# A change to a kernel

A Trainium2 kernel in raw Bass. Each change is traced through the code before it is run; then its result is given, and at the end why.

## The inputs

From the reference program:

~~~python
D_MODEL = 1024
BATCH = 1
SEQ = 1024
DEPTH = 1
GRID_W = 64
CTX_LEN = 256
RET_HEADS = 4
RET_DV = D_MODEL // (2 * RET_HEADS)
RET_DK = RET_DV // 2
HG_HEADS = 4
HG_DV = D_MODEL // (2 * HG_HEADS)
HG_DK = HG_DV
RET_QK_W = RET_HEADS * RET_DK
RET_V_W = RET_HEADS * RET_DV
HG_K_W = HG_HEADS * HG_DK
HG_V_W = HG_HEADS * HG_DV
PROJ_WIDTHS = (RET_QK_W, RET_QK_W, RET_V_W, RET_V_W, HG_K_W, HG_K_W, HG_K_W, HG_V_W, HG_V_W)
PROJ_W = sum(PROJ_WIDTHS)
CHUNK = 64
ROPE_BASE = 10000.0
EPS = 1e-6
N_EXPERTS = 32
TOP_K = 4
D_FF = D_MODEL
SWIGLU_LIMIT = 7.0
SWIGLU_ALPHA = 1.702
MOE_BLOCK = 128
kernel_name = "hybrid_retention_hgrn2_moe_dit"
_drawn_inputs = setup_inputs
def setup_inputs(seed: int = 0) -> dict:
    key = jax.random.key(seed)
    ks = jax.random.split(key, 20)
    f32 = jnp.float32
    sd = D_MODEL ** -0.5
    nrm = lambda k, s: jax.random.normal(k, s, f32)
    return {
        "x": nrm(ks[0], (BATCH, SEQ, D_MODEL)),
        "c": nrm(ks[1], (BATCH, D_MODEL)),
        "ctx": nrm(ks[2], (BATCH, CTX_LEN, D_MODEL)),
        "c_ctx": nrm(ks[3], (D_MODEL,)),
        "w_ada": nrm(ks[4], (DEPTH, D_MODEL, 6 * D_MODEL)) * sd,
        "b_ada": nrm(ks[5], (DEPTH, 6 * D_MODEL)) * 0.02,
        "norm_mix_w": 1.0 + 0.02 * nrm(ks[6], (DEPTH, D_MODEL)),
        "norm_ffn_w": 1.0 + 0.02 * nrm(ks[7], (DEPTH, D_MODEL)),
        "w_in": nrm(ks[8], (DEPTH, D_MODEL, PROJ_W)) * sd,
        "w_out": nrm(ks[9], (DEPTH, D_MODEL, D_MODEL)) * sd,
        "hg_lb": nrm(ks[10], (DEPTH + 1, 2, HG_K_W)) * 0.5,
        "hg_norm_w": 1.0 + 0.02 * nrm(ks[11], (DEPTH, HG_DV)),
        "router_w": nrm(ks[12], (DEPTH, D_MODEL, N_EXPERTS)) * sd,
        "router_b": nrm(ks[13], (DEPTH, N_EXPERTS)) * 0.01,
        "w1": nrm(ks[14], (DEPTH, N_EXPERTS, D_MODEL, 2 * D_FF)) * sd,
        "b1": nrm(ks[15], (DEPTH, N_EXPERTS, 2 * D_FF)) * 0.02,
        "w2": nrm(ks[16], (DEPTH, N_EXPERTS, D_FF, D_MODEL)) * (D_FF ** -0.5),
        "b2": nrm(ks[17], (DEPTH, N_EXPERTS, D_MODEL)) * 0.02,
        "norm_final_w": 1.0 + 0.02 * nrm(ks[18], (D_MODEL,)),
    }
def setup_inputs(seed=0):
    import zlib
    import numpy as np
    out = dict(_drawn_inputs(seed))
    spreads = {}
    factors = {'hg_lb': 2.714,
     'hg_norm_w': 2.982,
     'router_b': 2.855,
     'b1': 6.587,
     'b2': 8.0,
     'norm_final_w': 2.874}
    for name, (base, spread) in spreads.items():
        noise = np.random.default_rng([zlib.crc32(name.encode()), seed]).standard_normal(out[name].shape)
        drawn = base * np.exp(spread * noise) if base else spread * noise
        out[name] = jnp.asarray(drawn.astype(out[name].dtype))
    for name, factor in factors.items():
        out[name] = (out[name] * factor).astype(out[name].dtype)
    return out
~~~

## The kernel

This version passes the check below. Parts that the changes do not touch are left out, as marked.

~~~python
from contextlib import ExitStack
from itertools import accumulate
import numpy as np
import concourse.bass as bass
from concourse import mybir
F32 = mybir.dt.float32
F32R = mybir.dt.float32r
U32 = mybir.dt.uint32
I32 = mybir.dt.int32
ALU = mybir.AluOpType
ACT = mybir.ActivationFunctionType
AX = mybir.AxisListType
P = 128
D = 1024
KT = D // P
CTX, SEQ = 256, 1024
CT, LT = CTX // P, SEQ // P
NT = CT + LT
N = CTX + SEQ
HEADS = 4
# ... lines 21 to 23 left out
NE = 32
TOPK = 4
EPS = 1e-6
CAP = 256
LIMIT = 7.0
PARTS = SEQ // CAP
UNITS = NE + TOPK * SEQ // CAP
SLOTS = 4
WSLOT = 2048
PIECES, RING = 12, 4
SBUF_TOP = 229344
LEVELS = [64, 32, 16, 8, 4, 2, 1]
# ... lines 36 to 38 left out
def constants():
# ... lines 40 to 66 left out
    e, part = np.arange(NE)[:, None], CAP * np.arange(PARTS)[None]
# ... lines 68 to 78 left out
    def wait(self, n=None):
# ... lines 80 to 106 left out
def modulate(nc, m, dram, keep):
    with ExitStack() as ctx:
        t = Machine(nc, ctx).stage(keep)
        TURNS = 3
# ... lines 111 to 122 left out
        part = t.sb("part", [P, 2, 512])
# ... lines 124 to 150 left out
        ident = keep["ident"]
        block = ctx.enter_context(nc.Block())
        @block.sync
        def _(sp):
# ... lines 155 to 176 left out
        def _(act):
# ... lines 178 to 202 left out
        def _(v):
# ... lines 204 to 242 left out
            bias = cols[:, 0:16]
# ... lines 244 to 248 left out
        def _(pe):
# ... lines 250 to 257 left out
            def turn(i):
                pe.wait_ge(normed, i + 1)
                for b in range(2):
# ... lines 261 to 263 left out
                    for k in range(4):
                        tt = pe.transpose(tp[n % TURNS][:, k * P:(k + 1) * P], xt[:, i, (4 * b + k) * P:(4 * b + k + 1) * P], ident[:])
# ... lines 266 to 282 left out
            for j in range(16):
                tt = pe.transpose(pa[:, 2 * j:2 * j + 2], adar[0:2, j // 4, j % 4 * P:(j % 4 + 1) * P], ident[0:2, 0:2])
# ... lines 285 to 292 left out
def hgrn2(nc, m, dram, keep):
    with ExitStack() as ctx:
        t = Machine(nc, ctx).stage(keep)
        HT = LT // 2
        HALF_TILE = LEVELS[0]
        HN = HT * P
        NL = len(LEVELS)
# ... lines 300 to 306 left out
        slots, slots_r, uT, ulo, uhi, ident = keep["slots"], keep["slots_r"], keep["uT"], keep["uT_r"], keep["uhi"], keep["ident"]
        AN = CTX + HN
        at = lambda name, size, offset, dt=F32R: nc.alloc_sbuf_tensor_at(name, [P, size], dt, offset=offset)
        STEP = P + 1
# ... lines 311 to 321 left out
        kdec = [t.sb(f"h_kdec{d}", [P, N]) for d in range(2)]
        ktok0 = t.sb("h_ktok", [P, NT, P])
        ktok = [ktok0[:], kdec[0][:].rearrange("p (i n) -> p i n", n=P)]
# ... lines 325 to 347 left out
        bound = t.sb("h_bound", [P, HEADS, 2, 3])
# ... lines 349 to 369 left out
        tb = [t.ps("h_tb"), po]
        ups = ps + tb
        names = """const_in dve power_set bounds u_high u_low vw_high vw_low v_done v_copied val_in cw_high cw_low z_done z_copied z_sig logf
        q_done q_sig q_ready gw_high gw_low g_done g_copied g_in g_tanh g_sig gate_part gate_ready
        cumulated ahead_set middles keys_ready exped totals dec_ready turned ktok_ready u_done states lev_sum lev_sub lev_exp lev_mul lev_ready s_done
        picked st_ready o_done squared mean_ready root_ready o_ready early_high early_low rows_done rows_taken""".split()
        S = {x: t.sem("h_" + x) for x in names}
# ... lines 377 to 382 left out
        def chunk_used(e, n):
            h, i = divmod(n, 3)
            sem, count = (("z_done", 6 * h + 3), ("z_done", 6 * h + 6), ("q_done", 2 * h + 2))[i]
            e.wait_ge(S[sem], count)
        def values_out(e):
            for i in range(4):
                e.wait_ge(v_out[i], 16 * ((NT - i + 3) // 4))
# ... lines 390 to 395 stand in the diff
            if GROUPS <= n < GROUPS + LT:
                e.wait_ge(S["g_copied"], LT + n - GROUPS + 1)
                return
            h, i = divmod(n if n < GROUPS else n - LT, GROUPS)
            if i < 6:
                e.wait_ge(S["z_copied"], 6 * h + i + 1)
            else:
                e.wait_ge(S["q_ready"], 2 * h + i - 5)
        def key_pieces(h, d):
            return (keyA[d][:], slice(0, AN)), (keyB[h % 2][d][:], slice(AN, N))
        def cum_pieces(h):
            return (cumA[:], slice(0, AN)), (cumB[h % 2][:], slice(AN, N))
        def ahead_pieces(h):
            return tuple((x[:].rearrange("p (i n) -> p i n", n=STEP), part) for x, part in ((aheadA, slice(0, AN)), (aheadB[h % 2], slice(AN, N))))
# ... lines 410 to 413 left out
        def latent_ahead(h, half):
            x = ahead_pieces(h)[half][0]
            return x[:, :, 0:P] if half else x[:, CT:, 0:P]
        def tiles(x):
            return x.rearrange("p (i n) -> p i n", n=P)
        def gate_tanh(h):
            return last_sig[:] if h == HEADS - 1 else kdec[1][:, 0:SEQ]
# ... lines 421 to 425 left out
        def _(sp):
# ... lines 427 to 499 left out
        def _(pe):
            def values(x, which):
                tok = slice(x * P, (x + 1) * P)
                out = ps[x % 4]
                if which[0] == 0:
# ... lines 505 to 507 left out
                for n in which:
# ... lines 509 to 517 left out
            def turned_products(h, i, chunk, a, z):
# ... lines 519 to 524 left out
                out = pj[n % 2][:, 0:z - a]
                for k in range(KT):
                    pe.matmul(out, hi[:, k, :], uhi[:, k, a:z], start=(k == 0), stop=False)
                    pe.matmul(out, lo[:, k, :], uhi[:, k, a:z], start=False, stop=False)
# ... lines 529 to 535 stand in the diff
            def queries(h, j):
                turned_products(h, 6 + j, 2, CTX + j * 512, CTX + (j + 1) * 512).then_inc(S["q_done"], 1)
            def output_gates(x):
                pair, i = divmod(x, LT)
                if pair:
                    group_read(pe, x - 2)
                elif x < 4:
# ... lines 543 to 555 left out
            def early_rows(x):
                if x < 2:
                    pe.wait_ge(S["q_ready"], 2 * HEADS - 1 + x)
# ... lines 559 to 568 left out
                    mm = pe.matmul(out[:], ulo[:, k, tok], early_hi[half][:, c], start=False, stop=(k == KT - 1))
                mm.then_inc(S["rows_done"], 1)
            def turn_keys(h, n):
                d, g = divmod(n, 3)
# ... lines 573 to 593 stand in the diff
                    mm.then_inc(S["u_done"], 1)
            def scores(h, j):
                half, i = divmod(j, HT)
                out = ps[j % 4]
                if j >= 4:
                    pe.wait_ge(S["picked"], 2 * (LT * h + j - 3))
                elif j == 0:
                    pe.wait_ge(S["states"], 2 * (LT + 1) * h + LT + 1)
                elif j == 3:
                    pe.wait_ge(S["states"], 2 * (LT + 1) * (h + 1))
                if i == 0:
                    pe.wait_ge(S["lev_ready"], 2 * h + half + 1)
                pe.matmul(out[:, 0:P], wk[:, NL, i * P:(i + 1) * P], q[:, j * P:(j + 1) * P], start=True, stop=True)
# ... lines 607 to 616 left out
            def output(h, j):
                n = LT * h + j
                if j == 0:
                    pe.wait_ge(S["dec_ready"], 6 * h + 6)
                    pe.wait_ge(S["states"], 2 * (LT + 1) * (h + 1))
                pe.wait_ge(S["picked"], 2 * n + 1)
                pe.wait_ge(S["st_ready"], n + 1)
                if j == HT:
                    pe.wait_ge(S["o_ready"], LT * h + HT)
                at = slice((j % HT) * P, (j % HT + 1) * P)
# ... lines 627 to 639 left out
            for i in range(6):
                gates_of_keys(0, i)
            for x in range(FIRST_ROWS, NT - 2):
                values(x, (0, 1, 2))
            queries(0, 0)
            queries(0, 1)
            for x in range(NT - 2, NT):
                values(x, (0, 1, 2))
            for n in range(6):
                output_gates(n)
# ... lines 650 to 681 stand in the diff
                    queries(h + 1, 1)
# ... lines 683 to 694 stand in the diff
        @block.scalar
        def _(act):
            def high_rows(x):
# ... lines 698 to 700 left out
                act.activation(uhi[:, :, tok], uT[:, :, tok], ACT.Copy).then_inc(S["u_high"], 1)
            def high_values(half):
                act.wait_ge(keep["hv_w_in"][half], 16)
                act.activation(vhi[half][:], slots[2 + half][:], ACT.Copy).then_inc(S["vw_high"], 1)
            def high_chunk(n):
                act.wait_ge(w_in[n % 2], 16 * (n // 2 + 1))
                act.activation(Whi[n % 2], W[n % 2], ACT.Copy).then_inc(S["cw_high"], 1)
            def high_gates(pair):
                act.wait_ge(gw_in[pair], 16)
                act.activation(g_hi[pair][:], g_raw[pair][:], ACT.Copy).then_inc(S["gw_high"], 1)
            def high_early(half):
                act.wait_ge(keep["p_w_in"][half], 16)
                act.wait_ge(S["u_done"], 6 * HEADS)
                act.activation(early_hi[half][:], slots[half][:], ACT.Copy).then_inc(S["early_high"], 1)
            def value(x):
# ... lines 716 to 718 left out
                act.activation(vout[x % 4][:], ps[x % 4][:], ACT.Copy).then_inc(S["v_copied"], 1)
            def output_gate(x):
                act.wait_ge(S["g_done"], x + 1)
                if x >= 2:
# ... lines 723 to 729 stand in the diff
                    act.wait_ge(S["lev_ready"], 2 * h - 1)
                elif h >= 2:
# ... lines 732 to 761 stand in the diff
                    act.activation(qdec[0][:, half * HN:(half + 1) * HN], latent_cum(h, half), ACT.Exp).then_inc(S["exped"], 1)
                for half in range(2):
                    x = ahead_pieces(h)[half][0] if half else ahead_pieces(h)[half][0][:, CT:]
# ... lines 765 to 774 stand in the diff
                if h:
                    act.wait_ge(S["s_done"], LT * h)
                else:
                    act.wait_ge(S["v_done"], NT)
                act.activation(q[:, j * 512:(j + 1) * 512], pj[j][:], ACT.Tanh, scale=0.5).then_inc(S["q_sig"], 1)
            def turned_keys(h, n):
                d, g = divmod(n, 3)
# ... lines 782 to 788 stand in the diff
                if h == HEADS - 1:
                    act.wait_ge(S["lev_ready"], 2 * h)
                act.activation(gate_tanh(h), gate_row, ACT.Tanh, scale=0.5).then_inc(S["g_tanh"], 1)
                act.wait_ge(S["g_tanh"], h + 1)
                act.activation(gate_tanh(h), gate_tanh(h), ACT.Copy, scale=0.5, bias=0.5).then_inc(S["g_sig"], 1)
            def early_rows(x):
                act.wait_ge(S["rows_done"], x + 1)
                if x == 0:
                    act.wait_ge(S["lev_ready"], 2 * (HEADS - 1))
                    act.wait_ge(S["lev_sub"], DIFF * (HEADS - 1))
                    act.wait_ge(S["gate_part"], HEADS)
# ... lines 800 to 802 left out
                act.activation(keep["rqk"][:, row_of(x), :], pj[x % 2][:], ACT.Copy).then_inc(S["rows_taken"], 1)
            def first_level(h, half):
                act.wait_ge(S["s_done"], LT * h + half * HT)
# ... lines 806 to 812 left out
                for i in range(HT):
                    mf, mb = fwd[:, i, 0, HALF_TILE - 1:HALF_TILE], bwd[:, i, 1, 0:1]
                    act.activation(k4[:, i, 0], fwd[:, i, 0], ACT.Exp, scale=-1.0, bias=mf)
                    k = act.activation(k4[:, i, 1], bwd[:, i, 1], ACT.Exp, bias=middle[:, h % 2, 1, half * HT + i:half * HT + i + 1])
# ... lines 817 to 822 left out
            def levels(h, half, which):
                for l in which:
                    if l == 0:
                        first_level(h, half)
                        continue
                    act.wait_ge(S["lev_sub"], DIFF * h + half * DIFF // 2 + 4 * l)
                    for x in (wk, wq):
                        act.activation(x[:, l, :], x[:, l, :], ACT.Exp).then_inc(S["lev_exp"], 1)
            def roots(h, half):
                act.wait_ge(S["o_done"], LT * h + (half + 1) * HT)
                act.wait_ge(S["o_ready"], LT * h)
                for j in range(half * HT, half * HT + HT):
                    if h or j:
                        act.wait_ge(S["squared"], LT * h + j)
                    act.activation(sq[:], po[:, (j % HT) * P:(j % HT + 1) * P], ACT.Square, accum_out=ms[:, j:j + 1]).then_inc(S["squared"], 1)
# ... lines 838 to 843 left out
            high_chunk(0)
# ... lines 845 to 850 left out
            high_chunk(1)
            value(2)
            value(3)
            for i in range(6):
                copy_z(0, i)
# ... lines 856 to 869 stand in the diff
            query_sig(0, 0)
            query_sig(0, 1)
            output_gate(0)
            query_decays(0)
            for n in range(6):
                if n:
                    output_gate(n)
                turned_keys(0, n)
                levels(0, 0, (n,))
            for x in range(6, 2 * LT):
                output_gate(x)
                if x == 6:
# ... lines 882 to 927 stand in the diff
            def levels(h, half, which):
                g.wait_ge(S["s_done"], LT * h + half * HT)
                if h == 0 and half == 0:
                    g.wait_ge(S["v_done"], NT)
                    values_out(g)
                for l in which:
                    hl = LEVELS[l]
                    nb = P // (2 * hl)
                    by_tile = lambda x: x.rearrange("p i (b f n) -> p i b f n", f=2, n=hl)
                    fwd, bwd = by_tile(tiles(latent_cum(h, half))), by_tile(latent_ahead(h, half))
                    k4, q4 = by_tile(tiles(wk[:, l, :])), by_tile(tiles(wq[:, l, :]))
                    mf = fwd[:, :, :, 0, hl - 1:hl].to_broadcast((P, HT, nb, hl))
                    mb = bwd[:, :, :, 1, 0:1].to_broadcast((P, HT, nb, hl))
                    for out, x, y in ((k4[:, :, :, 0], mf, fwd[:, :, :, 0]), (k4[:, :, :, 1], bwd[:, :, :, 1], mb),
                                      (q4[:, :, :, 0], mb, bwd[:, :, :, 0]), (q4[:, :, :, 1], fwd[:, :, :, 1], mf)):
                        g.tensor_tensor(out, x, y, ALU.subtract).then_inc(S["lev_sub"], 1)
            def gates(h):
                g.wait_ge(S["g_sig"], h + 1)
                g.tensor_tensor(gate_row, gate_tanh(h), gate_row, ALU.mult).then_inc(S["gate_part"], 1)
                g.wait_ge(S["gate_part"], h + 1)
                g.tensor_tensor(gate, gate, nw[:].unsqueeze(1).to_broadcast((P, LT, P)), ALU.mult).then_inc(S["gate_ready"], 1)
            def roots(h, half):
                x = ms[:, half * HT:(half + 1) * HT]
                g.wait_ge(S["squared"], LT * h + (half + 1) * HT)
# ... lines 952 to 957 left out
            for h in range(-1, HEADS):
# ... lines 959 to 961 left out
                if h + 1 < HEADS:
                    g.wait_ge(S["cumulated"], 6 * h + 12)
# ... lines 964 to 971 left out
        def _(v):
# ... lines 973 to 985 left out
            def low_chunk(n):
                v.wait_ge(S["cw_high"], n + 1)
                v.tensor_tensor(Wlo[n % 2], W[n % 2], Whi[n % 2].bitcast(F32), ALU.subtract).then_inc(S["cw_low"], 1)
            def low_gates(pair):
                v.wait_ge(S["gw_high"], MADE[pair])
                v.tensor_tensor(g_lo[pair][:], g_raw[pair][:], g_hi[pair][:].bitcast(F32), ALU.subtract).then_inc(S["gw_low"], 1)
# ... lines 992 to 994 left out
            def cumulate(h, d):
                v.wait_ge(S["logf"], 4 * h + 2 * d + 2)
                if d == 0:
                    (a, _), (b, _) = cum_pieces(h)
                    for x in (a[:, 0:HN], a[:, HN:AN], b):
                        v.tensor_tensor_scan(x, scan[:, 0:x.shape[1]], x, 0.0, ALU.mult, ALU.add).then_inc(S["cumulated"], 1)
                    return
                v.wait_ge(S["ahead_set"], 2 + h % 2)
                (a, _), (b, _) = ahead_pieces(h)
                for x in (a[:, 0:HT], a[:, HT:], b):
                    for i in range(x.shape[1]):
                        y = v.tensor_tensor_scan(x[:, i, 1:STEP], scan[:, 0:P], x[:, i, 1:STEP], 0.0, ALU.mult, ALU.add)
                    y.then_inc(S["cumulated"], 1)
            def set_ahead(x):
                v.memset(x[:].rearrange("p (i n) -> p i n", n=STEP)[:, :, 0:1], 0.0).then_inc(S["ahead_set"], 1)
            def keys(h, d):
                v.wait_ge(S["logf"], 4 * h + 2 * d + 2)
                for x, _ in key_pieces(h, d):
                    v.tensor_scalar(x, x, bound[:, h, d, 2:3], bound[:, h, d, 1:2], ALU.mult, ALU.add).then_inc(S["keys_ready"], 1)
            def queries(h, j):
                v.wait_ge(S["q_sig"], 2 * h + j + 1)
                at = slice(j * 512, (j + 1) * 512)
                v.scalar_tensor_tensor(q[:, at], q[:, at], 1.0, pj[j][:], ALU.add, ALU.mult).then_inc(S["q_ready"], 1)
            def middles(h, d):
                v.wait_ge(S["cumulated"], 6 * h + 3 * d + 3)
                for half in range(2):
                    c = (latent_ahead(h, half) if d else tiles(latent_cum(h, half)))[:, :, HALF_TILE - 1 + d]
                    v.tensor_scalar(middle[:, h % 2, d, half * HT:(half + 1) * HT], c, -1.0, None, ALU.mult).then_inc(S["middles"], 1)
            def decayed_keys(h, d):
                middles(h, d)
                v.wait_ge(S["exped"], 6 * h + 1 + 2 * d)
                v.wait_ge(S["keys_ready"], 4 * h + 2 * d + 2)
                for x, part in key_pieces(h, d):
                    v.tensor_tensor(kdec[d][:, part], kdec[d][:, part], x, ALU.mult).then_inc(S["dec_ready"], 1)
            def decayed_queries(h, d):
                v.wait_ge(S["exped"], 6 * h + 5 + d)
                v.wait_ge(S["q_ready"], 2 * h + 2)
                v.tensor_tensor(qdec[d], qdec[d], q, ALU.mult).then_inc(S["dec_ready"], 1)
            def level(h, half, l):
                lo, hl = half * HN, LEVELS[l]
                k0, k1 = (latent_key(h, d, half) for d in range(2))
                at = 4 * NL * h + half * 2 * NL
                if l == 0:
                    v.wait_ge(S["s_done"], LT * h + half * HT)
                    if h == 0 and half == 0:
                        v.wait_ge(S["v_done"], NT)
                    v.tensor_tensor(wk[:, NL, :], k0, k1, ALU.add).then_inc(S["lev_sum"], 1)
                k4 = view(wk[:, l, :], hl)
                v.wait_ge(S["lev_exp"], at + 2 * l + 1)
                v.tensor_tensor(k4[:, :, 0], k4[:, :, 0], view(k0, hl)[:, :, 0], ALU.mult).then_inc(S["lev_mul"], 1)
                v.tensor_tensor(k4[:, :, 1], k4[:, :, 1], view(k1, hl)[:, :, 1], ALU.mult).then_inc(S["lev_mul"], 1)
                v.wait_ge(S["lev_exp"], at + 2 * l + 2)
                v.tensor_tensor(wq[:, l, :], wq[:, l, :], q[:, lo:lo + HN], ALU.mult).then_inc(S["lev_ready" if l == NL - 1 else "lev_mul"], 1)
            def states(h, d):
                s = Steps(v, S["states"], 2 * (LT + 1) * h + (LT + 1) * d)
                v.wait_ge(S["totals"], 4 * h + 4)
                v.wait_ge(S["o_done"], LT * h)
                if h == 0:
                    v.wait_ge(S["g_done"], 2 * LT)
                v.wait_ge(S["u_done"], 6 * h + 3 * d + 3)
                U = lambda i: ups[3 * d + i // 4][:, (i % 4) * P:(i % 4 + 1) * P]
# ... lines 1056 to 1059 left out
                for j in order:
                    to = j + 1 if d == 0 else j - 1
                    s.link(v.scalar_tensor_tensor(x[:, to, :], x[:, j, :], a[:, CT + j:CT + j + 1], U(CT + j), ALU.mult, ALU.add))
                assert s.n == LT + 1
            def pick(h, j):
                n = LT * h + j
                v.wait_ge(S["s_done"], n + 1)
                if n:
                    v.wait_ge(S["st_ready"], n)
                if n >= 2:
                    v.wait_ge(S["o_done"], n - 1)
                v.tensor_tensor(st[j % 2][:], ps[j % 4][:, 0:P], far[:], ALU.mult).then_inc(S["picked"], 1)
                v.tensor_tensor(picked[:], ps[j % 4][:, P:P + NF * FB].rearrange("p (r n) -> p r n", r=NF), masks[:], ALU.mult).then_inc(S["picked"], 1)
                v.wait_ge(S["picked"], 2 * n + 2)
                v.tensor_reduce(near[j % 2][:], picked[:].rearrange("p r n -> p n r"), AX.X, ALU.add).then_inc(S["st_ready"], 1)
            def finish(h, half):
                v.wait_ge(S["root_ready"], 2 * h + half + 1)
                v.wait_ge(S["gate_ready"], h + 1)
                for j in range(half * HT, half * HT + HT):
                    v.scalar_tensor_tensor(gate[:, j, :], po[:, (j % HT) * P:(j % HT + 1) * P], ms[:, j:j + 1], gate[:, j, :], ALU.mult, ALU.mult).then_inc(S["o_ready"], 1)
# ... lines 1080 to 1090 left out
            low_chunk(0)
            for x in range(6, NT):
                low_rows(x)
            low_chunk(1)
            v.memset(power[:], -0.5).then_inc(S["power_set"], 1)
            v.wait_ge(keep["lb_ready"], 2)
            for n, (src, sign) in enumerate([(keep["lb"], 1.0), (keep["oml"], 1.0), (keep["oml"], -1.0)]):
                v.tensor_scalar(bound[:, :, :, n], src[:].rearrange("p (d h) -> p h d", d=2), sign, None, ALU.mult).then_inc(S["bounds"], 1)
            low_chunk(2)
            v.wait_ge(S["bounds"], 3)
            v.wait_ge(S["const_in"], 64)
            for h in range(-1, HEADS):
                now, more = h >= 0, h + 1 < HEADS
                if now:
                    pick(h, 0)
                    pick(h, 1)
                    if more:
# ... lines 1108 to 1161 stand in the diff
def load_row_weights(sp, dram, keep, n, half):
    i = (2 * n + half) % SLOTS
    w = dram["w_in"][0].rearrange("(k p) n -> p k n", p=P)[:, half * (KT // 2):(half + 1) * (KT // 2), ROW_JOBS[n]:ROW_JOBS[n] + 512]
    sp.dma_start(keep["slots"][i][:].rearrange("p (k n) -> p k n", k=KT // 2), w).then_inc(keep["p_w_in"][i], 16)
def project_retention(nc, m, dram, keep):
    with ExitStack() as ctx:
# ... lines 1168 to 1182 left out
        S = {x: t.sem("p_" + x) for x in names}
# ... lines 1184 to 1195 left out
        def _(sp):
# ... lines 1197 to 1222 left out
        def _(g):
            t.clear_stale(g)
        @block.tensor
        def _(pe):
# ... lines 1227 to 1254 left out
        def _(act):
# ... lines 1256 to 1274 left out
        def _(v):
# ... lines 1276 to 1305 left out
            def rotate(i):
                a = keep["rqk"][:, CT + i, :].rearrange("p (g f d) -> p g f d", g=2 * HEADS, f=2)
                to = keep["rqk"][:, CT + i, :].rearrange("p (h q f d) -> p q h f d", h=HEADS, q=2, f=2)
# ... lines 1309 to 1329 left out
def retention(nc, m, dram, keep):
    with ExitStack() as ctx:
# ... lines 1332 to 1344 left out
        tb = [t.ps(f"r_tb{i}") for i in range(2)]
# ... lines 1346 to 1350 left out
        S = {x: t.sem("r_" + x) for x in names}
        o = keep["ret_o"]
        ident = keep["ident"]
# ... lines 1354 to 1357 left out
        def _(sp):
# ... lines 1359 to 1362 left out
        def _(pe):
            def turn_qk(h):
                pe.wait_ge(S["qdT_ready"], 2 * h)
                for g in range(2):
                    for i in range(4):
                        tt = pe.transpose(tb[g][:, i * P:(i + 1) * P], rqk[:, CT + 4 * g + i, h * P:(h + 1) * P], ident[:])
                    tt.then_inc(S["qk_turned"], 1)
            def turn_qd(h):
                pe.wait_ge(S["qd_ready"], h + 1)
                for g in range(2):
                    pe.wait_ge(S["qT_ready"], 2 * h + g + 1)
                    pe.wait_ge(S["kT_ready"], 2 * h + g + 1)
                    for i in range(4):
                        tt = pe.transpose(tb[g][:, i * P:(i + 1) * P], qd[h % 2][:, 4 * g + i, :], ident[:])
                    tt.then_inc(S["qd_turned"], 1)
            def updates(h):
                pe.wait_ge(S["kd_ready"], h + 1)
                if h:
                    pe.wait_ge(S["states_ready"], h)
                for g in range(3):
                    for i in range(4 if g < 2 else 2):
                        mm = pe.matmul(pu[g][:, i * P:(i + 1) * P], kd[h % 2][:, 4 * g + i, :], rv[:, 4 * g + i, h * P:(h + 1) * P], start=True, stop=True)
                    mm.then_inc(S["u_done"], 1)
# ... lines 1386 to 1413 left out
            for h in range(HEADS):
                more = h + 1 < HEADS
# ... lines 1416 to 1427 left out
        def _(g):
            t.clear_stale(g)
        @block.scalar
        def _(act):
            def decayed_keys(h):
                if h >= 2:
                    act.wait_ge(S["u_done"], 3 * (h - 1))
                for b in range(2):
                    d = dcol[:, h, 2 + b:3 + b]
                    act.activation(kd[h % 2][:, 0:CT, b * RDK:(b + 1) * RDK], rqk[:, 0:CT, (HEADS + h) * RDK:(HEADS + h + 1) * RDK], ACT.Copy, scale=d)
                    x = act.activation(kd[h % 2][:, CT:, b * RDK:(b + 1) * RDK], both(h)[:, :, RDK:], ACT.Copy, scale=d)
                x.then_inc(S["kd_ready"], 1)
            def decayed_queries(h):
                if h >= 2:
                    act.wait_ge(S["qd_turned"], 2 * (h - 1))
                for b in range(2):
                    x = act.activation(qd[h % 2][:, :, b * RDK:(b + 1) * RDK], both(h)[:, :, 0:RDK], ACT.Copy, scale=dcol[:, h, b:b + 1])
                x.then_inc(S["qd_ready"], 1)
# ... lines 1446 to 1491 left out
        def _(v):
            c = Steps(v, S["dve"])
            def states(h):
# ... lines 1495 to 1498 left out
                U = lambda b, i: pu[i // 4][b * RDK:(b + 1) * RDK, (i % 4) * P:(i % 4 + 1) * P]
# ... lines 1500 to 1516 left out
            def finish(h, g):
                x = ms[h % 2][:, 4 * g:4 * g + 4]
                v.wait_ge(S["root_ready"], 2 * h + g + 1)
                v.reciprocal(x, x).then_inc(S["inverted"], 1)
                v.wait_ge(S["inverted"], 2 * h + g + 1)
                for j in range(4 * g, 4 * g + 4):
                    v.scalar_tensor_tensor(o[:, h, j, :], po[g][:, (j % 4) * P:(j % 4 + 1) * P], ms[h % 2][:, j:j + 1], gate[:, j, h * P:(h + 1) * P], ALU.mult, ALU.mult).then_inc(S["o_ready"], 1)
# ... lines 1524 to 1534 left out
def route(nc, m, dram, keep):
    with ExitStack() as ctx:
# ... lines 1537 to 1539 left out
        scale, shift = t.sb("o_scale", [P, D]), t.sb("o_shift", [P, D])
# ... lines 1541 to 1567 left out
        pick = t.sb("o_pick", [P, LT, TOPK, NE])
# ... lines 1569 to 1574 left out
        more = t.sb("o_more", [NE, 3, PARTS])
# ... lines 1576 to 1578 left out
        tb = [t.ps(f"o_tb{i}") for i in range(2)]
        py = [t.ps(f"o_py{j}", [P, 2, 512]) for j in range(2)]
# ... lines 1581 to 1585 left out
        S = {n: t.sem("o_" + n) for n in names}
        v_out, sum_out = ([t.sem(f"o_{n}{j}") for j in range(2)] for n in ("v_out", "sum_out"))
        x_in = [t.sem(f"o_x_in{j}") for j in range(XS)]
        ident = keep["ident"]
        b1rows = x[0][:, 0:4 * P].rearrange("p (t q) -> p t q", t=4)
        raw, wlo, whi = keep["slots"], keep["slots_r"], keep["whi"]
        yo, bias = keep["yo"], keep["bias"]
# ... lines 1593 to 1596 left out
        def _(sp):
# ... lines 1598 to 1634 left out
        def _(pe):
            def turn_merged(i):
# ... lines 1637 to 1640 left out
                for n in range(2):
                    for k in range(4):
                        src = keep["ret_o"][:, k, i, :] if n == 0 else keep["hg_o"][:, i, k * P:(k + 1) * P]
                        tt = pe.transpose(tb[n][:, k * P:(k + 1) * P], src, ident[:])
# ... lines 1645 to 1676 left out
            def logits(i):
                pe.wait_ge(S["v_ready"], i + 1)
                pe.wait_ge(S["mlo_ready"], 2 * min(LT, i + 3))
                for n in range(2):
                    for k in range(4):
                        tt = pe.transpose(tb[n][:, k * P:(k + 1) * P], vv[i % 2][:, (4 * n + k) * P:(4 * n + k + 1) * P], ident[:])
# ... lines 1683 to 1728 left out
            for i in range(4):
                tt = pe.transpose(tb[0][:, i * P:(i + 1) * P], b1rows[:, i, :], ident[:])
            tt.then_inc(S["b1_turned"], 1)
        @block.scalar
        def _(act):
# ... lines 1734 to 1782 left out
        def _(v):
# ... lines 1784 to 1920 left out
        def _(g):
# ... lines 1922 to 1933 left out
    for name, tiles in (("rqk", NT), ("rv", NT), ("rg", LT)):
# ... lines 1935 to 1952 left out
def load_piece(sp, dram, keep, raw, i, e):
    w = (dram["w1"] if i < 8 else dram["w2"])[0][e, :, :].rearrange("a (k p) n -> p (a k) n", p=P)
    if i < 8:
        col = (i // 2 % 2) * D + (i // 4) * 512
        w = w[:, i % 2 * (KT // 2):(i % 2 + 1) * (KT // 2), col:col + 512]
        to = raw[:].rearrange("p (k n) -> p k n", k=KT // 2)
    else:
        w = w[:, 2 * (i - 8):2 * (i - 8) + 2, :]
        to = raw[:].rearrange("p (k n) -> p k n", k=2)
    sp.dma_start(to, w).then_inc(keep["w_in"][i], 16)
def experts(nc, m, dram, keep):
    with ExitStack() as ctx:
# ... lines 1965 to 1967 left out
        more = [t.sb_twice(f"e_slot{i}", [P, WSLOT]) for i in range(SLOTS, PIECES)]
        raw = keep["slots"] + [x[0] for x in more]
        wlo = keep["slots_r"] + [x[1] for x in more]
        whi, yo, bias = keep["whi"], keep["yo"], keep["bias"]
# ... lines 1972 to 1990 left out
        tb = [t.ps(f"e_tb{i}") for i in range(2)]
# ... lines 1992 to 1994 left out
        S = {n: t.sem("e_" + n) for n in names}
        total_in = [t.sem(f"e_total_in{i}") for i in range(LT)]
        gath = [t.sem(f"e_gath{i}") for i in range(NB)]
        ident, U, own = keep["ident"], keep["units"], keep["own"]
# ... lines 1999 to 2009 left out
        STEP = {1: [2, 2, 2, 2], 2: [1, 1, 1, 1, 2, 2]}
# ... lines 2011 to 2018 left out
        def _(sp):
# ... lines 2020 to 2054 left out
        def _(g):
# ... lines 2056 to 2133 left out
        def _(pe):
            n_units = units_of(pe)
            def turn(src, at, bank):
                for k in range(4):
                    tt = pe.transpose(tb[bank][:, k * P:(k + 1) * P], src[:, (4 * at + k) * P:(4 * at + k + 1) * P], ident[:])
# ... lines 2139 to 2254 left out
        def _(act):
# ... lines 2256 to 2266 left out
            with act.Fori(0, n_units) as u:
                cnt = count_of(act, u)
                base = u * GROUPS + FIRST
                def body(nb):
                    def part(to, k4, b, g):
# ... lines 2272 to 2329 left out
            def pick(u):
                v.tensor_copy(pick1[0:2 * NE], own[0:2 * NE, bass.ds(u, 1)].to_broadcast((2 * NE, P))).then_inc(S["pick_ready"], 1)
                v.tensor_copy(pick2[2 * NE:], own[2 * NE:, bass.ds(u, 1)].to_broadcast((2 * NE, P))).then_inc(S["pick_ready"], 1)
                v.tensor_copy(bcol[:], keep["b1T"][:, :, bass.ds(expert_of(v, u), 1)].rearrange("p c e -> p (c e)")).then_inc(S["bcol_ready"], 1)
# ... lines 2334 to 2466 left out
            ident=m.sb("ident", [P, P]), const_in=m.sem("const_in"),
# ... lines 2468 to 2508 left out
~~~

## The check

Each version is built for the chip and then run in the instruction-level simulator with its race detector on. The run must end, and the outputs must be finite and agree with the reference within bounds. A version can fail by a data race, a semaphore race, a deadlock, NaN or inf, wrong values, a read of memory that it has not written, or a refusal by the build. The simulator fills memory that was never written with NaN and refuses most reads of bytes that still belong to an earlier tile. The race detector takes semaphore waits and drains, with what follows from them, as order. Queue order serves between TensorE's matmuls and transposes, except in the row-tile case below; on another engine it does not order a compute instruction's write after an earlier compute instruction's read, whatever the distance. It also counts as data races, when nothing orders them, two engines on one PSUM bank and 32-partition quadrant, reads included; two matmuls from different row tiles of one tiling mode into one bank and quadrant; and two Pool instructions in which different Q7 cores both read or both write the same 16 partitions, the cores being counted from each operand's start partition. A wait on an engine's compute instruction covers its earlier compute instructions. Most reads of SBUF or PSUM bytes last written under another tensor's name are refused, padding included.

## Change 1, to the kernel above

~~~diff
--- before.py
+++ after.py
@@ -390,6 +390,11 @@
         def gates_out(e, n):
             for i in range(2):
                 e.wait_ge(g_out[i], 16 * (n // 2))
+        def columns(h, i):
+            d, j = divmod(i, 3)
+            return d, (2, 0, 1)[j] if h and d == 0 else j
+        def turn_bank(n):
+            return tb[n == 4]
         def group(h, i):
             return i if h == 0 else LT + GROUPS * h + i
         def group_read(e, n):
@@ -529,7 +534,7 @@
                     mm = pe.matmul(out, hi[:, k, :], ulo[:, k, a:z], start=False, stop=(k == KT - 1))
                 return mm
             def gates_of_keys(h, i):
-                d, j = divmod(i, 3)
+                d, j = columns(h, i)
                 if h == 0:
                     pe.wait_ge(S["u_low"], RNG[j][1] // P)
                 turned_products(h, i, d, *RNG[j]).then_inc(S["z_done"], 1)
@@ -573,21 +578,21 @@
                 pe.wait_ge(S["dec_ready"], 6 * h + 2 * d + 2)
                 if n == 0:
                     pe.wait_ge(S["states"], 2 * (LT + 1) * h)
-                if n == 1:
+                if n == 4:
                     pe.wait_ge(S["o_ready"], LT * h)
-                pe.wait_ge(S["ktok_ready"], 6 * h + max(0, n - 1))
+                pe.wait_ge(S["ktok_ready"], 6 * h + (0, 1, 2, 3, 3, 4)[n])
                 for i in range(min(4, NT - 4 * g)):
                     c = 4 * g + i
-                    tt = pe.transpose(tb[n % 2][:, i * P:(i + 1) * P], kdec[d][:, c * P:(c + 1) * P], ident[:])
+                    tt = pe.transpose(turn_bank(n)[:, i * P:(i + 1) * P], kdec[d][:, c * P:(c + 1) * P], ident[:])
                 tt.then_inc(S["turned"], 1)
-            def updates(h):
+            def updates(h, which):
                 pe.wait_ge(S["picked"], 2 * LT * h)
                 pe.wait_ge(S["val_in"], 16 * (h + 1))
                 if h == 0:
                     pe.wait_ge(S["g_copied"], LT)
-                for n in range(6):
+                for n in which:
                     d, g = divmod(n, 3)
-                    pe.wait_ge(S["ktok_ready"], 6 * h + n + 1)
+                    pe.wait_ge(S["ktok_ready"], 6 * h + (6 if n == 4 else n + 1))
                     for i in range(min(4, NT - 4 * g)):
                         c = 4 * g + i
                         mm = pe.matmul(ups[n][:, i * P:(i + 1) * P], ktok[d][:, c, :], val[:, c, :], start=True, stop=True)
@@ -650,32 +655,34 @@
                 turn_keys(0, n)
             for x in range(6, LT + 2):
                 output_gates(x)
-            updates(0)
+            updates(0, range(6))
             for x in range(LT + 2, 2 * LT):
                 output_gates(x)
-            gates_of_keys(1, 0)
-            gates_of_keys(1, 1)
+            for i in range(3):
+                gates_of_keys(1, i)
             for h in range(HEADS):
                 more = h + 1 < HEADS
                 for j in range(HT):
                     scores(h, j)
                     if j >= 2:
                         output(h, j - 2)
-                if more:
-                    gates_of_keys(h + 1, 2)
-                else:
+                if not more:
                     early_rows(EARLY_FIRST)
                 for j in range(HT - 2, HT):
                     output(h, j)
                 if more:
                     for i in range(3, 6):
                         gates_of_keys(h + 1, i)
+                    turn_keys(h + 1, 0)
                     queries(h + 1, 0)
+                    turn_keys(h + 1, 1)
                 else:
                     for x in range(EARLY_FIRST + 1, EARLY):
                         early_rows(x)
                 for j in range(HT, LT):
                     scores(h, j)
+                    if more and j == HT:
+                        turn_keys(h + 1, 2)
                     if j >= HT + 2:
                         output(h, j - 2)
                 if more:
@@ -683,12 +690,16 @@
                 for j in range(LT - 2, LT):
                     output(h, j)
                 if more:
-                    for n in range(6):
-                        turn_keys(h + 1, n)
-                    updates(h + 1)
                     if h + 2 < HEADS:
                         gates_of_keys(h + 2, 0)
+                    turn_keys(h + 1, 3)
+                    turn_keys(h + 1, 4)
+                    updates(h + 1, range(3))
+                    turn_keys(h + 1, 5)
+                    updates(h + 1, range(3, 6))
+                    if h + 2 < HEADS:
                         gates_of_keys(h + 2, 1)
+                        gates_of_keys(h + 2, 2)
                     else:
                         for x in range(EARLY_FIRST):
                             early_rows(x)
@@ -723,7 +734,7 @@
                     act.wait_ge(g_out[x % 2], 16 * (x // 2))
                 act.activation(gout[x % 2][:], gate_bank(x)[:, 0:PAIR], ACT.Copy).then_inc(S["g_copied"], 1)
             def copy_z(h, i):
-                d, j = divmod(i, 3)
+                d, j = columns(h, i)
                 a, z = RNG[j]
                 act.wait_ge(S["z_done"], 6 * h + i + 1)
                 if j < 2 and h:
@@ -732,30 +743,30 @@
                     act.wait_ge(S["lev_ready"], 2 * h - 2)
                 to = keyA[d][:, a:z] if j < 2 else keyB[h % 2][d][:]
                 act.activation(to, pj[i % 2][:, 0:z - a], ACT.Copy).then_inc(S["z_copied"], 1)
-            def logs(h):
-                for d in range(2):
-                    act.wait_ge(S["z_copied"], 6 * h + 3 * d + 3)
-                    for x, _ in key_pieces(h, d):
-                        act.activation(x, x, ACT.Sigmoid).then_inc(S["z_sig"], 1)
+            def key_sigmoids(h, d):
+                act.wait_ge(S["z_copied"], 6 * h + 3 * d + 3)
+                for x, _ in key_pieces(h, d):
+                    act.activation(x, x, ACT.Sigmoid).then_inc(S["z_sig"], 1)
+            def key_logs(h, d):
                 if h:
                     act.wait_ge(S["lev_sub"], DIFF * (h - 1) + DIFF // 2)
                 if h == 1:
                     gates_out(act, 2 * LT)
-                for d in range(2):
-                    act.wait_ge(S["z_sig"], 4 * h + 2 * d + 2)
-                    for (x, _), (to, _), (ahead, _) in zip(key_pieces(h, d), cum_pieces(h), ahead_pieces(h)):
-                        act.activation(ahead[:, :, 1:STEP] if d else to, tiles(x) if d else x, ACT.Ln, scale=bound[:, h, d, 1:2], bias=bound[:, h, d, 0:1]).then_inc(S["logf"], 1)
-            def key_decays(h):
-                act.wait_ge(S["cumulated"], 6 * h + 3)
+                act.wait_ge(S["z_sig"], 4 * h + 2 * d + 2)
+                for (x, _), (to, _), (ahead, _) in zip(key_pieces(h, d), cum_pieces(h), ahead_pieces(h)):
+                    act.activation(ahead[:, :, 1:STEP] if d else to, tiles(x) if d else x, ACT.Ln, scale=bound[:, h, d, 1:2], bias=bound[:, h, d, 0:1]).then_inc(S["logf"], 1)
+            def key_decays(h, d):
+                act.wait_ge(S["cumulated"], 6 * h + 3 * d + 3)
+                if d:
+                    act.wait_ge(S["gate_part"], h)
+                    for x, part in ahead_pieces(h):
+                        act.activation(tiles(kdec[1][:, part]), x[:, :, 0:P], ACT.Exp).then_inc(S["exped"], 1)
+                    return
                 act.wait_ge(S["u_done"], 6 * h)
                 for x, part in cum_pieces(h):
                     for i, to in enumerate(range(part.start, part.stop, P)):
                         k = act.activation(kdec[0][:, to:to + P], tiles(x)[:, i], ACT.Exp, scale=-1.0, bias=tiles(x)[:, i, P - 1:P])
                 k.then_inc(S["exped"], 1)
-                act.wait_ge(S["cumulated"], 6 * h + 6)
-                act.wait_ge(S["gate_part"], h)
-                for x, part in ahead_pieces(h):
-                    act.activation(tiles(kdec[1][:, part]), x[:, :, 0:P], ACT.Exp).then_inc(S["exped"], 1)
             def query_decays(h):
                 act.wait_ge(S["o_done"], LT * h)
                 for half in range(2):
@@ -765,10 +776,12 @@
                     for i in range(HT):
                         k = act.activation(tiles(qdec[1])[:, half * HT + i], x[:, i, 0:P], ACT.Exp, scale=-1.0, bias=x[:, i, P:STEP])
                 k.then_inc(S["exped"], 1)
-            def totals(h):
-                for x, part in cum_pieces(h):
+            def totals(h, d):
+                if d == 0:
+                    act.wait_ge(S["states"], 2 * (LT + 1) * h)
+                for x, part in () if d else cum_pieces(h):
                     act.activation(total[:, 0, part.start // P:part.stop // P], tiles(x)[:, :, P - 1], ACT.Exp).then_inc(S["totals"], 1)
-                for x, part in ahead_pieces(h):
+                for x, part in ahead_pieces(h) if d else ():
                     act.activation(total[:, 1, part.start // P:part.stop // P], x[:, :, P], ACT.Exp).then_inc(S["totals"], 1)
             def query_sig(h, j):
                 act.wait_ge(S["q_done"], 2 * h + j + 1)
@@ -782,7 +795,7 @@
                 m_ = min(4, NT - 4 * g)
                 act.wait_ge(S["turned"], 6 * h + max(3, n + 1) if d else 6 * h + n + 1)
                 act.wait_ge(S["u_done"], 6 * h)
-                act.activation(ktok[d][:, 4 * g:4 * g + m_, :], tb[n % 2][:, 0:m_ * P].rearrange("p (i n) -> p i n", i=m_), ACT.Copy).then_inc(S["ktok_ready"], 1)
+                act.activation(ktok[d][:, 4 * g:4 * g + m_, :], turn_bank(n)[:, 0:m_ * P].rearrange("p (i n) -> p i n", i=m_), ACT.Copy).then_inc(S["ktok_ready"], 1)
             def gate_sig(h):
                 act.wait_ge(S["g_in"], 16 * (h + 1))
                 act.wait_ge(S["turned"], 6 * (h + 1))
@@ -856,14 +869,19 @@
                 if i == 4:
                     high_chunk(2)
             act.wait_ge(S["bounds"], 3)
-            logs(0)
+            for d in range(2):
+                key_sigmoids(0, d)
+            for d in range(2):
+                key_logs(0, d)
             value(4)
             value(5)
-            key_decays(0)
+            for d in range(2):
+                key_decays(0, d)
             value(6)
             high_gates(1)
             value(7)
-            totals(0)
+            for d in range(2):
+                totals(0, d)
             value(8)
             high_gates(0)
             value(9)
@@ -882,46 +900,65 @@
                     levels(0, 0, (6,))
                 if x == LT + 2:
                     high_chunk(3)
+            copy_z(1, 0)
             gate_sig(0)
             for h in range(HEADS):
                 more = h + 1 < HEADS
                 if more:
                     high_chunk(3 * h + 4)
-                    for i in range(2):
+                    for i in range(1, 3):
                         copy_z(h + 1, i)
+                    key_sigmoids(h + 1, 0)
+                    key_logs(h + 1, 0)
                 else:
                     for x in range(EARLY_FIRST):
                         early_rows(x)
                 for l in range(NL):
                     levels(h, 1, (l,))
+                    if more and l == 0:
+                        key_decays(h + 1, 0)
+                    if more and l == 1:
+                        copy_z(h + 1, 3)
+                        high_chunk(3 * h + 5)
+                    if more and l == 2:
+                        copy_z(h + 1, 4)
                     if l == 3:
                         roots(h, 0)
-                    if more and l in (0, 1, 3, 5):
-                        copy_z(h + 1, (2, 3, None, 4, None, 5)[l])
-                    elif not more and l in (1, 3, 5):
+                    if more and l == 4:
+                        totals(h + 1, 0)
+                        copy_z(h + 1, 5)
+                    if more and l >= 5:
+                        turned_keys(h + 1, l - 5)
+                    if not more and l in (1, 3, 5):
                         early_rows(EARLY_FIRST + l // 2)
-                    if more and l == 4:
-                        high_chunk(3 * h + 5)
                 if more:
-                    logs(h + 1)
-                    key_decays(h + 1)
+                    key_sigmoids(h + 1, 1)
+                    turned_keys(h + 1, 2)
+                    key_logs(h + 1, 1)
+                    if h + 2 < HEADS:
+                        high_chunk(3 * h + 6)
                     query_sig(h + 1, 0)
+                    key_decays(h + 1, 1)
+                    first_level(h + 1, 0)
                 elif EARLY > EARLY_FIRST + 3:
                     early_rows(EARLY - 1)
                 roots(h, 1)
                 if more:
                     query_sig(h + 1, 1)
+                    turned_keys(h + 1, 3)
+                    levels(h + 1, 0, (1,))
+                    turned_keys(h + 1, 4)
+                    levels(h + 1, 0, (2,))
+                    turned_keys(h + 1, 5)
+                    totals(h + 1, 1)
                     if h + 2 < HEADS:
-                        high_chunk(3 * h + 6)
-                    query_decays(h + 1)
-                    totals(h + 1)
-                    for n in range(6):
-                        turned_keys(h + 1, n)
-                        levels(h + 1, 0, ((), (0,), (), (1,), (), (2,))[n])
-                    if h + 2 == HEADS:
+                        copy_z(h + 2, 0)
+                    else:
                         high_early(0)
                         high_early(1)
-                    levels(h + 1, 0, range(3, NL))
+                    levels(h + 1, 0, (3,))
+                    query_decays(h + 1)
+                    levels(h + 1, 0, range(4, NL))
                     gate_sig(h + 1)
         @block.gpsimd
         def _(g):
@@ -1108,54 +1145,65 @@
                         low_chunk(3 * h + 4)
                     pick(h, 2)
                     pick(h, 3)
+                    if more:
+                        cumulate(h + 1, 0)
                     for l in range(NL):
                         level(h, 1, l)
+                        if more and l == 0:
+                            keys(h + 1, 0)
+                        if more and l == 1:
+                            decayed_keys(h + 1, 0)
+                        if l == 2 and more:
+                            low_chunk(3 * h + 5)
                         if l == 4:
                             finish(h, 0)
-                        if l == 5 and more:
-                            low_chunk(3 * h + 5)
                     pick(h, HT)
-                if more:
-                    cumulate(h + 1, 0)
+                    pick(h, HT + 1)
+                elif more:
+                    cumulate(0, 0)
+                    keys(0, 0)
                 if h == 0:
                     v.wait_ge(S["g_done"], 2 * LT)
                     set_ahead(aheadB[1])
-                if now:
-                    pick(h, HT + 1)
-                    pick(h, HT + 2)
                 if more:
                     cumulate(h + 1, 1)
                 if now:
+                    pick(h, HT + 2)
                     pick(h, HT + 3)
-                if more:
-                    keys(h + 1, 0)
-                    decayed_keys(h + 1, 0)
+                if more and now:
                     keys(h + 1, 1)
                     decayed_keys(h + 1, 1)
-                    if now:
-                        queries(h + 1, 0)
-                        finish(h, 1)
-                        queries(h + 1, 1)
-                        if h + 2 < HEADS:
-                            low_chunk(3 * h + 6)
-                    else:
-                        low_gates(1)
-                        low_gates(0)
-                        queries(0, 0)
-                        queries(0, 1)
-                    decayed_queries(h + 1, 0)
-                    decayed_queries(h + 1, 1)
+                    if h + 2 < HEADS:
+                        low_chunk(3 * h + 6)
+                    queries(h + 1, 0)
                     for l in range(NL):
                         level(h + 1, 0, l)
+                        if l == 1:
+                            finish(h, 1)
+                            queries(h + 1, 1)
                         if l == 4 and h + 2 == HEADS:
                             low_early(0)
                             low_early(1)
-                        if now and l == NL - 2:
+                        if l == NL - 2:
                             states(h + 1, 0)
-                    if not now:
-                        low_chunk(3)
-                        states(0, 0)
+                    decayed_queries(h + 1, 0)
+                    decayed_queries(h + 1, 1)
                     states(h + 1, 1)
+                elif more:
+                    decayed_keys(0, 0)
+                    keys(0, 1)
+                    decayed_keys(0, 1)
+                    low_gates(1)
+                    low_gates(0)
+                    queries(0, 0)
+                    queries(0, 1)
+                    decayed_queries(0, 0)
+                    decayed_queries(0, 1)
+                    for l in range(NL):
+                        level(0, 0, l)
+                    low_chunk(3)
+                    states(0, 0)
+                    states(0, 1)
                 else:
                     finish(h, 1)
 ROW_JOBS = [O_RQ, O_RV, O_RG]
~~~

### Trace

1. The hunks in order.
 - Helpers: `columns(h, i)` permutes d=0 columns to (2, 0, 1) for h>0; `turn_bank(n)` gives `tb[1]` (which is `po`) for n=4 only, else `tb[0]`.
 - PE `gates_of_keys`, `turn_keys`, `updates(h, which)`: new waits on `o_ready` at n=4 and on `ktok_ready` (0,1,2,3,3,4).
 - PE main loop: all three d=0 groups come early; turns interleave with scores and outputs.
 - ACT: `copy_z`, `key_sigmoids`, `key_logs`, `key_decays`, `totals` split by d; `turned_keys` uses `turn_bank`; main order changed.
 - DVE: `cumulate`, `keys`, `decayed_keys` for d=0 move into the level loop; `decayed_queries` move after the levels.

2. `columns` and `copy_z`. For h=1, i=0 gives j=2, so range `RNG[2]` goes to `keyB[1][0]`; i=1, 2 give j=0, 1 into `keyA[0]`. PE and ACT both call `columns`, and both use `pj[i % 2]`-style banks numbered by group, so a product and its copy agree. The wait `if j < 2 and h:` guards keyA and the `elif h >= 2` guards keyB by `lev_ready` 2h-2. At `copy_z(1,1)` the keyA wait is `lev_ready` 2h-1 = 1, the first half of head 0, which reads keyA. These close.

3. Does `copy_z(h+2, 0)` on ACT deadlock? It stands after `totals(h+1,1)` and before `levels(h+1,0,(3,))`, with target head H=h+2 >= 2, j=2, so it waits `lev_ready` 2H-2 = 2h+2: both halves of head h. DVE made these in `level(h,1,6)`, before `states`, so they precede. It also waits `z_done` 6H+1, from PE `gates_of_keys(h+2,0)`, placed before `turn_keys(h+1,3)`. That PE call needs `cw_low` for chunk 3(h+2), from `high_chunk(3*h+6)` after `key_logs(h+1,1)` and DVE `low_chunk(3*h+6)` after `decayed_keys(h+1,1)`.

4. DVE `decayed_keys(h+1,1)` waits `exped` 6H+3 with H=h+1, from ACT `key_decays(H,1)`. On ACT, between `high_chunk(3h+6)` and `key_decays(H,1)` stands `query_sig(H,0)`, which waits `q_done` 2H+1 and `s_done` LT*H = all eight scores of head h.
 - PE: `queries(H,0)` is issued before scores HT..LT-1; scores need `picked` from DVE picks.
 - `scores(h,7)` needs `picked` 2(LT*h+4), pick(h,3). Picks 0..3 are made early. Fine.
 - Scores for j>=HT need `lev_ready` 2h+2, from DVE `level(h,1,6)`, needing ACT `lev_exp` for all seven levels. ACT does levels 0..6 before `query_sig`. Fine.

5. ACT inside the level loop: at l=5 and l=6 ACT runs `turned_keys(H,0)` and `(H,1)`.
 - `turned_keys(H,0)` waits `turned` 6H+1, PE `turn_keys(H,0)`, which is after `gates_of_keys(H,3..5)`, with `dec_ready` 6H+d... and `states` 2(LT+1)H = both directions of head h, done long before.
 - `gates_of_keys(H,5)` needs its bank freed by `copy_z(H,3)`, issued at l=1, and `turned_products` needs chunk 3h+5, high at l=1 and low on DVE at l=2. DVE `level(h,1,2)` needs `lev_exp` of l=2; ACT reaches levels l=2 after `high_chunk` and `copy_z(H,3)`.
 - `copy_z(H,3)` at l=1 comes BEFORE `high_chunk(3h+5)`, and waits `z_done` 6H+4 from `gates_of_keys(H,3)`, with d=1.

6. Does `gates_of_keys(H,3)` need chunk 3h+5? Chunks per head are z0, z1, q (`chunk_used` counts z_done+3, z_done+6, q_done+2). Head 0 takes chunks 0, 1, 2, so head H takes 3H, 3H+1, 3H+2 = 3h+3, 3h+4, 3h+5. So d=1 uses chunk 3h+4, whose high is at the start of the ACT loop and whose low is DVE `low_chunk(3h+4)`. Chunk 3h+5 is the query chunk. `copy_z(H,3)` before it is harmless.

7. PE position: `gates_of_keys(H,3)` follows outputs 0..3 of head h. `output(h,0)` waits `dec_ready` 6h+6 and `states` 2(LT+1)(h+1). For h>=1 DVE now runs `decayed_queries(h,·)` after the levels of half 0, before `states(h,1)`; all precede `pick(h,0)`. `scores(h,0)` needs `lev_ready` 2h+1 and `states` for d=0, both earlier on DVE. Good.

8. Count of `dec_ready`: per head, two for d=0, two for d=1, two queries, in that order still. `turn_keys` waits 6H+2 and 6H+4. For H>=1 the order is d0, d1, then queries. Sums hold.

9. Count of `exped`: per head it must be key d0 (1), key d1 (+2 = 3), query d0 halves (+2 = 5), d1 (+1 = 6). `decayed_keys(h,1)` waits 6h+3, `decayed_queries(h,d)` waits 6h+5+d. ACT order for H: `key_decays(H,0)`, `key_decays(H,1)`, `query_decays(H)`. Matches.

10. Count of `totals`: d0 twice at l=4, d1 twice after `turned_keys(H,5)`. DVE `states(H,0)` waits 4H+4, placed after `level(H,0,5)`. ACT `totals(H,1)` precedes levels 3..6. Fine. The early d0 write to `total` is guarded by `states` 2(LT+1)H, the previous head's reads.

11. `ktok_ready` versus bank `tb[0]`. Turns n=0,1,2,3,5 use `tb[0]`, n=4 uses `po`. n=1 waits 6H+1, n=2 6H+2, n=3 6H+3, n=5 6H+4 (turn 3 copied). n=4 waits `o_ready` LT*H, all `finish` of head h. `ups = ps + tb`: `ups[4]` is `tb[0]`, `ups[5]` is `po`, if `ps` has four. `updates` n=4 waits `ktok_ready` 6H+6, covering turn 5's read of tb[0]; `updates` n=5 waits 6H+6, after turn 4's copy of po. Closed.

12. Order for `o_ready`: `turn_keys(H,4)` waits DVE `finish(h,1)`, now after `level(H,0,1)`. That needs `lev_exp` 4·NL·H+4: ACT `levels(H,0,(1,))`, after `turned_keys(H,3)`, before `turned_keys(H,4)`. `turn_keys(H,3)` precedes `turn_keys(H,4)`. `finish(h,1)` needs `root_ready`, ACT `roots(h,1)` earlier, and the Pool's. DVE `queries(H,0)` before levels needs `q_sig`, given. `queries(H,1)` needs `query_sig(H,1)`, before `turned_keys(H,3)`, whose `q_done` comes from `queries(h+1,1)` on PE. No cycle.

13. Does `level(H,0,0)` multiply by q columns from `queries(H,0)` only? Half 0 uses `q[:, 0:HN]` = 512 columns, j=0. DVE waits only `q_sig` and `lev_exp`, not `q_ready`, before reading q. `queries(H,0)` writes q on DVE and previously `decayed_queries` stood between, with its `q_ready` 2h+2 wait.

14. Is that read now ordered? Head H: `queries(H,0)` increments `q_ready` to 2H+1. `level(H,0,0)` waits `s_done`, `lev_exp`; then reads `q[:, 0:512]`. 
 The three DVE operations between (`wk` sum, two `k4` products) raise `lev_sum` and `lev_mul`, and `level` waits on neither. The second `lev_exp` wait, 4·NL·H+2, is met by ACT's `first_level(H,0)`, which sits before `roots(h,1)`; no printed line there waits on `q_ready`. PE's `group_read` for `gates_of_keys(h+2,0)` does wait `q_ready` 2H+1, and through `turned_keys(H,3)` it reaches the exponentials of level 1, but not level 0. Lines 806 to 812 and 817 to 822 of `first_level` are left out. On the printed lines, the first read of new q rests on Vector queue order alone. The Trainium skill's VectorE page says the pipeline drain does not make a same-engine read after write safe, though it also reports that one intervening operation removed the stale read.

15. Remaining ACT reuse. `key_logs(H,0)` overwrites `cumA`, read earlier on ACT by `query_decays(h)` and `totals(h,0)`. `copy_z(H,1)` waits `lev_ready` 2h+1, which follows from ACT's later exponentials of levels 4 to 6, and so covers those reads. Half 1 reads `cumB`, a different buffer. `kdec[0]`, which doubles as `ktok[1]`, is guarded by `u_done` 6H; `kdec[1]` by `gate_part` H. These are closed.

16. Weighing. Banks, counts and cross-engine cycles close in the printed lines. The exposed place is `level(H,0,0)` multiplying by q for H=1 to 3, after `queries(H,0)`, with the `q_ready` wait moved behind it in `decayed_queries`. Values would probably be right because of the three intervening operations, so the likely failure is a reported data race; a pass remains possible if the detector accepts a Vector read at that distance.

Verdict before the run: it fails with a data race (chance of passing: 47 in 100).

### Result

The version failed with a data race.

~~~text
RaceCondition: Single-core race (core 0)
READ(slot3) without proper synchronization with prior op WRITE(slot3) which is DVE instruction #245, but this READ is only synchronized with DVE instructions through #241.
Prior Instruction I-5268 : DVE TensorScalarPtr wait:S[h_q_sig]>=3 out=[dt.float32@slot3_set:[[2048, 128], [1, 512]]] in=[dt.float32@slot3_set:[[2048, 128], [1, 512]], 1, dt.float32@h_pj0_set:[[512, 128], [1, 512]]] op0=AluOpType.add reverse0=False op1=AluOpType.mult reverse1=False apply_transpose=False is_tensor_scalar_addr=False is_scalar_tensor_tensor=True is_tensor_tensor_scan=False negate_second_output=False  update:S[h_q_ready]++1
Current Instruction I-5275 : DVE TensorTensor wait:S[h_lev_exp]>=30 out=[dt.float32@h_wq_set:[[3584, 128], [1, 512]]] in=[dt.float32@h_wq_set:[[3584, 128], [1, 512]], dt.float32@slot3_set:[[2048, 128], [1, 512]]] op=AluOpType.mult  update:S[h_lev_mul]++1
~~~

## Trying a fix

Step 14 found this. I-5268 is `queries(1, 0)` (`h_q_sig` 3 = 2·1+1) and I-5275 the `wq` product of `level(1, 0, 0)` (`h_lev_exp` 30 = 4·7+2), reading `q` in `slot3` without a `q_ready` wait. Heads 2 and 3 share it.

~~~diff
--- before.py
+++ after.py
@@ -1081,4 +1081,6 @@
                 v.tensor_tensor(k4[:, :, 0], k4[:, :, 0], view(k0, hl)[:, :, 0], ALU.mult).then_inc(S["lev_mul"], 1)
                 v.tensor_tensor(k4[:, :, 1], k4[:, :, 1], view(k1, hl)[:, :, 1], ALU.mult).then_inc(S["lev_mul"], 1)
+                if l == 0:
+                    v.wait_ge(S["q_ready"], 2 * h + half + 1)
                 v.wait_ge(S["lev_exp"], at + 2 * l + 2)
                 v.tensor_tensor(wq[:, l, :], wq[:, l, :], q[:, lo:lo + HN], ALU.mult).then_inc(S["lev_ready" if l == NL - 1 else "lev_mul"], 1)
~~~

Before level 0's first read of `q`, the Vector engine now waits for `q_ready` 2h+1, raised by its own earlier `queries(h, 0)`; later levels inherit that order. In half 1 the count is 2h+2, already awaited by `decayed_queries`, and in head 0 both are met, so no cycle or count changes. The run stopped in head 1, so a race in the moved Scalar or Tensor work, likely around left-out waits, may still be hidden. Chance of passing: 77 in 100.

The patched version passed the check.

The run confirms that `q_ready` 2h+1 orders the first read of `q` in heads 1 to 3, and that no further fault shows in the simulator; the patched version was not run on a chip. It cures the fault where the read stands and keeps the moved order. Head 0 and half 1 gain only a wait already met. One wait before the level loop that follows `queries(h + 1, 0)` would also serve.

## Why change 1 failed

The check takes semaphore waits and drains, with what follows from them, as order. Its text grants queue order only between TensorE instructions, so a Vector read of bytes that an earlier Vector instruction wrote needs a wait or an explicit drain that covers the write. Before the change, `decayed_queries` with `v.wait_ge(S["q_ready"], 2 * h + 2)` stood before every level.

On a chip, the VectorE page finds back-to-back read after write stale, but reports one intervening DVE op removes it. Three ops stand between, a 512-column sum and two 256-column products, so by that measurement only the checker objects. No chip run of this kernel exists.

The trace in hindsight. The forecast of the trace was right, for the right cause. Steps 13 and 14 decided it, naming `level(H,0,0)` reading q with no `q_ready` wait.

Step 1: that `cumulate` for d=0 moves into the level loop is false. `cumulate(h + 1, 0)` stands before that loop, after `pick(h, 3)`; only `keys` and `decayed_keys` are inside it. Nor is `copy_z` split by d; it only takes its d and j from `columns`.

Step 5: "`turned_products` needs chunk 3h+5" for `gates_of_keys(H,5)` is false. It passes d = 1, so the chunk is 3h+4; step 6 corrects this.

Step 13: "waits only `q_sig` and `lev_exp`" is false. `level` also waits `s_done` at l = 0, as step 14 says.

Step 14's `group_read` claim rests on left-out lines of `turned_products`, and the call `gates_of_keys(h+2,0)` exists only for h+2 < HEADS. `first_level` was partly left out; the message settles that nothing there ordered the write. The pass of the patched version supports the other closures in the simulator.

To carry over. When a block holding a same-engine wait is moved later on an engine other than TensorE, list every reader that relied on that wait in the old order and check that the write is still ordered before each one's first read, by a wait on its completion, by an explicit drain or by what follows from other waits or drains.
